# A change to a kernel

A Trainium2 kernel in raw Bass. Each change is traced through the code before it is run; then its result is given, and at the end why.

## The inputs

From the reference program:

~~~python
D_MODEL = 1024
BATCH = 1
SEQ = 256
DEPTH = 2
CHUNK = 64
Q_BLOCK = 128
CONV_DIM = D_MODEL // 2
CONV_WIDTH = 3
HG_HEADS = 4
HG_DK = 128
HG_DV = (D_MODEL // 2) // HG_HEADS
HG_FDIM = HG_HEADS * HG_DK
HG_WIDTH = HG_HEADS * HG_DV
SB_HEADS = 16
SB_HEAD_DIM = D_MODEL // SB_HEADS
SB_WIDTH = SB_HEADS * SB_HEAD_DIM
D_FF = 4 * D_MODEL
N_EVEN = (DEPTH + 1) // 2
N_ODD = DEPTH // 2
AB_IN = 3 * CONV_DIM + 2 * HG_FDIM + 2 * HG_WIDTH
AB_MIX = CONV_DIM + HG_WIDTH
AB_SPLITS = [CONV_DIM, 2 * CONV_DIM, 3 * CONV_DIM,
             3 * CONV_DIM + HG_FDIM, 3 * CONV_DIM + 2 * HG_FDIM,
             3 * CONV_DIM + 2 * HG_FDIM + HG_WIDTH]
EPS = 1e-6
SSM_GROUP = 16
N_GROUPS = D_MODEL // SSM_GROUP
SSM_STATE = 64
N_HEADS = 16
HEAD_DIM = D_MODEL // N_HEADS
ATTN_DIM = N_HEADS * HEAD_DIM
D_FF_2 = 4 * D_MODEL
N_A_LAYERS = DEPTH // 2
N_B_LAYERS = DEPTH - N_A_LAYERS
RMS_EPS = 1e-6
DT_MIN = 1e-3
DT_MAX = 1e-1
_drawn_inputs = setup_inputs
def setup_inputs(seed=0):
    out = dict(first_inputs(seed))
    for name, value in second_inputs(seed + 1).items():
        if name != "x":
            out[name + "_2"] = value
    return out
def setup_inputs(seed=0):
    import zlib
    import numpy as np
    out = dict(_drawn_inputs(seed))
    spreads = {}
    factors = {'norm_mix': 4.422,
     'norm_mlp': 20.273,
     'hg_norm': 64.0,
     'lb_logits': 6.332,
     'q_norm': 200.0,
     'k_norm': 200.0,
     'mix_norm_2': 60.011,
     'ssm_log_dt_2': 27.096,
     'ssm_a_re_2': 64.0,
     'ssm_a_im_2': 24.896,
     'ssm_b_re_2': 36.504,
     'ssm_b_im_2': 34.632,
     'ssm_c_re_2': 35.336,
     'ssm_c_im_2': 35.848,
     'kv_norm_2': 57.532,
     'mlp_norm_2': 31.239,
     'w_qkv': 5.119,
     'w_out_c': 5.06,
     'b_f_2': 7.678}
    for name, (base, spread) in spreads.items():
        noise = np.random.default_rng([zlib.crc32(name.encode()), seed]).standard_normal(out[name].shape)
        drawn = base * np.exp(spread * noise) if base else spread * noise
        out[name] = __import__('jax').numpy.asarray(drawn.astype(out[name].dtype))
    for name, factor in factors.items():
        out[name] = (out[name] * factor).astype(out[name].dtype)
    return out
~~~

## The kernel

This version passes the check below. Parts that the changes do not touch are left out, as marked.

~~~python
from contextlib import ExitStack
import numpy as np
import concourse.bass as bass
from concourse import mybir
F32 = mybir.dt.float32
F32R = mybir.dt.float32r
I32 = mybir.dt.int32
ALU = mybir.AluOpType
ACT = mybir.ActivationFunctionType
AX = mybir.AxisListType
P = 128
D = 1024
S = 256
KT = D // P
FF = 4 * D
CW = 2 * P
NB = S // P
EPS = 1e-6
UNITS = 6 * D // P
START_GROUPS = 4
ADA_COLS = 7 * 512 + P
MLP_CHUNKS = FF // CW
HG_HEADS = 4
HEADS = 16
HD = D // HEADS
ARENA = 24576
GROUPS = 64
GC = 16
# ... lines 29 to 31 left out
W = P + S
# ... lines 33 to 40 left out
Q_IN, Q_V0, Q_OUT0, Q_MLP0 = 0, 12, 14, 18
Q_QK, Q_V1, Q_OUT1, Q_MLP1 = 50, 58, 62, 66
# ... lines 43 to 46 left out
MLP_AT = (Q_MLP0, Q_MLP1, Q_MLP2, Q_MLP3)
# ... lines 48 to 51 left out
    def mark(self, *key):
        self.n += 1
        self.table[(self.name,) + key] = self.n
        return self.sem, 1
    def at(self, *key):
        return self.sem, self.table.get((self.name,) + key, 1)
    def last(self):
        return self.sem, self.n
# ... lines 60 to 65 left out
def write(nc, p, out, table):
    ctx = ExitStack()
    with ctx:
        pe, vec, act, pool, sp = nc.tensor, nc.vector, nc.scalar, nc.gpsimd, nc.sync
# ... lines 70 to 87 left out
        ident = sb("ident", [P, P])
        ones = sb("ones", [P, P])
        ones_h = sb("ones_h", [P, P])
        blk = sb("ones_blk", [P, P])
        eps16 = sb("eps_16th", [P, 1])
        eps = sb("eps", [P, 1])
# ... lines 94 to 96 left out
        rstd = sb("rstd", [P, S])
        gain = sb("gain", [P, KT])
        small = sb("small", [P, 64])
        arena = sb("arena", [P, ARENA])
# ... lines 101 to 103 left out
        ah = sb("mlp_hi", [P, 2 * S], F32R)
        al = sb("mlp_lo", [P, 2 * S], F32R)
        ptile = sb("params", [P, sum(w for _, w in PARAM_COLS)])
        PS = ctx.enter_context(nc.psum_tensor("PS", [P, 4096], F32))
        act_y = act_a
        par = {}
# ... lines 110 to 113 left out
        def bank(b, n=512):
            return PS[:, b * 512:b * 512 + n]
# ... lines 116 to 128 left out
        pool_step = signal("gpsimd_step")
        w_lo = signal("w_lo_ready")
        vec_mod = signal("modulation_ready")
        vec_norm = signal("vector_norm_step")
        vec_out = signal("vector_evacuated")
        vec_mlp = signal("vector_mlp_step")
        vec_mix = signal("vector_mixer_step")
        w_hi = signal("w_hi_ready")
        act_norm = signal("scalar_norm_step")
        ada_row = signal("ada_rows_copied")
        act_out = signal("scalar_evacuated")
        act_mlp = signal("scalar_mlp_step")
        act_mix = signal("scalar_mixer_step")
        w_used = signal("w_used")
# ... lines 143 to 146 left out
        pe_mix = signal("tensor_mixer_step")
# ... lines 148 to 151 left out
        u1, vt1, work1 = carve(16 * S, NB * D, ARENA - 16 * S - NB * D)
        qk1 = u1.rearrange("p (m t) -> p m t", m=16)
        vt1 = vt1.rearrange("p (b n) -> p b n", b=NB)
# ... lines 155 to 159 left out
        masks = [arena[:, ARENA - 1024 + n * P:ARENA - 1024 + (n + 1) * P] for n in range(8)]
# ... lines 161 to 205 left out
            pool.tensor_copy(masks[7], ident[:]).then_inc(*pool_step.mark("masks"))
# ... lines 207 to 225 left out
        def pe_group(g, row_bank=7):
            if g >= START_GROUPS + 1:
                pe.wait_ge(*ada_row.at(g - 1))
            for kh in range(2):
                t, here, n = ada_slot(g, kh)
                t = t.rearrange("p (a k n) -> p a k n", a=4, k=4)
                pe.wait_ge(here, 16 * n)
                for k in range(4):
                    for a in range(4):
                        m = pe.matmul(PS[32 * a:32 * a + 32, row_bank * 512:row_bank * 512 + P],
                                      cpad[:, 4 * kh + k, :], t[:, a, k, :], start=kh == 0 and k == 0,
                                      stop=kh == 1 and k == 3, skip_group_check=True, tile_position=(0, 32 * a))
                m.then_inc(*ada_read.mark(2 * (g - START_GROUPS) + kh))
        def act_rows(g, row_bank=7):
            act.wait_ge(*ada_read.at(2 * (g - START_GROUPS) + 1))
            if g >= 4:
                act.wait_ge(*ada_col.at(g - 4))
            act.activation(ada_rows[:, g % 4, :], bank(row_bank, P), ACT.Copy).then_inc(*ada_row.mark(g))
        def pe_columns(g, at=ADA_COLS):
            pe.wait_ge(*ada_row.at(g))
            pe.matmul(PS[:, at + 4 * g:at + 4 * g + 4], ada_rows[:, g % 4, :], ident[:, 0:97:32],
                      start=True, stop=True, skip_group_check=True).then_inc(*ada_col.mark(g))
        def vec_mod_add(a0, a1, at=ADA_COLS):
            vec.wait_ge(*ada_col.at(a1 // 4 - 1))
            vec.tensor_tensor(mod[:, a0:a1], PS[:, at + a0:at + a1], par["ada_b"][:, a0:a1],
                              ALU.add).then_inc(*vec_mod.mark(a1))
            vec.wait_ge(*vec_mod.last())
# ... lines 253 to 271 left out
        def pe_up(q, o_of, token_major=False, wide=False, first=None, apart=False, norm=None, free=False):
# ... lines 273 to 314 left out
        def half_bank(q, b=0):
            return lambda t: PS[:, (b + q % 2) * 512 + t * S:(b + q % 2) * 512 + (t + 1) * S]
        def pe_gemm(q0, n, evacuated, token_major=False, first=None, norm=None, after=None, free=False,
                    banks=None):
            for i in range(n):
# ... lines 320 to 322 left out
                pe_up(q, (banks or half_bank)(q), token_major, first=first if i == 0 else None,
                      norm=norm if i == 0 else None, free=free and i == n - 1)
                if after is not None and i in after:
                    after[i]()
        def act_copies(q0, n, dst, token_major=False, scale=None, before_last=None):
# ... lines 328 to 341 left out
        def vec_scaled(q0, n, dst, scale=None, before=None, after=None, b=0):
            for i in range(n):
# ... lines 344 to 347 left out
                vec.wait_ge(*w_used.at(q))
                o, z = dst[:, 2 * i:2 * i + 2, :], bank(b + q % 2).rearrange("p (a t) -> p a t", a=2)
                if scale is None:
                    m = vec.tensor_tensor(o, z, rstd2, ALU.mult)
                else:
                    m = vec.scalar_tensor_tensor(o, z, scale, rstd2, ALU.mult, ALU.mult)
# ... lines 354 to 363 stand in the diff
                for t in range(2):
                    tile = 2 * i + t
                    c = gate[:, tile:tile + 1] if gate is not None else one[:]
                    vec.scalar_tensor_tensor(x[:, tile, :], bank(q % 2)[:, t * S:(t + 1) * S], c,
                                             x[:, tile, :], ALU.mult, ALU.add).then_inc(
# ... lines 369 to 378 stand in the diff
            for k in range(KT):
                act_tile_hi(j, k, g, q0 + n - 1)
            for k in range(KT - per, KT):
                act_tile_square(j, k)
# ... lines 383 to 419 left out
        def split_of(j):
            return lambda k: act_norm.at(j, "hi", k), lambda k: vec_norm.at(j, "lo", k)
# ... lines 422 to 472 left out
        def pe_mlp(l, j, groups=None, between=None):
# ... lines 474 to 485 left out
            def down(q, c):
# ... lines 487 to 503 left out
                for i, (w, a) in enumerate(((wh, ah), (wh, al), (wl, ah))):
                    pe.wait_ge(*(act_mlp.at(l, c, "hi"), vec_mlp.at(l, c, "lo"), w_lo.at(q, 0))[i])
                    for kk in range(2):
# ... lines 507 to 510 left out
                        for n in range(KT):
                            m = pe.matmul(PS[:, n * S:(n + 1) * S], w[:, kk, n * P:(n + 1) * P],
                                          a[:, kk * S:(kk + 1) * S],
                                          start=c == 0 and kk == 0 and n % 2 == 0 and i == 0, stop=False,
                                          skip_group_check=True)
                m.then_inc(*w_used.mark(q))
            if l < 2:
                pe.wait_ge(*vec_norm.at(j, "shift lo"))
            up(q0, 0)
            for c in range(MLP_CHUNKS):
# ... lines 521 to 531 stand in the diff
            q0 = MLP_AT[l]
            def square(c):
                act.wait_ge(*vec_mlp.at(l, c, "evacuated"))
                if l < 2:
# ... lines 536 to 539 left out
                    act.wait_ge(*act_mlp.last())
# ... lines 541 to 549 left out
            for c in range(MLP_CHUNKS - 1):
# ... lines 551 to 553 left out
                if between is not None:
                    act_prep(q + 2)
                    square(c + 1)
# ... lines 557 to 564 stand in the diff
            split(MLP_CHUNKS - 1, q - 1)
            if q + 1 < TOTAL:
                act_prep(q + 1)
        def vec_mlp_program(l, j, between=None):
            q0 = MLP_AT[l]
            a2 = act_a[:].rearrange("p (a t) -> p a t", a=2)
            def evacuate(q, c):
                vec.wait_ge(*w_used.at(q))
# ... lines 573 to 602 left out
        def vec_mlp_end(l, j, gate, g=None):
# ... lines 604 to 737 left out
            def settle():
                vec.wait_ge(*vec_mix.last())
# ... lines 740 to 758 left out
        def vec_mixer0():
            lb, oml = small[:, 16:20], small[:, 20:24]
            def settle():
                vec.wait_ge(*vec_mix.last())
# ... lines 763 to 849 left out
            vec.wait_ge(*act_mix.at("hgrn root"))
            vec.reciprocal(kl[:, 0:S], kl[:, 0:S]).then_inc(*vec_mix.mark("hgrn rstd"))
            for h in range(HG_HEADS):
                vec.wait_ge(*pe_mix.at("hgrn spread", h))
                vec.tensor_tensor(heads(y_)[:, h, :], heads(y_)[:, h, :], hgrn_spread(h), ALU.mult).then_inc(
                    *vec_mix.mark("hgrn y", 4 + h))
            for m in range(4, 8):
# ... lines 857 to 877 stand in the diff
                act_prep(q + 1)
# ... lines 879 to 884 stand in the diff
                        act_wait_free(q, k)
                        act.activation(hh[:, k, :], xn[:, k, :], ACT.Identity, bias=shift[:, k:k + 1]).then_inc(
                            *act_norm.mark(2, "hi in full", k))
                if i < 8:
                    act.wait_ge(*vec_out.at(q))
# ... lines 890 to 905 stand in the diff
                        vec.scalar_tensor_tensor(hl[:, k, :], xn[:, k, :], shift[:, k:k + 1],
                                                 hh[:, k, :].bitcast(F32), ALU.add, ALU.subtract).then_inc(
                            *vec_norm.mark(2, "lo in full", k))
                if i < 8:
                    vec.wait_ge(*w_used.at(q))
                    b = qkv_bank(i, 0) + S
# ... lines 912 to 921 stand in the diff
            pe.matmul(o, vt[:, 0, h * HD:(h + 1) * HD], w_s0, start=True, stop=False, skip_group_check=True)
# ... lines 923 to 929 stand in the diff
            vec.wait_ge(*act_mix.at(name, "hi", pr))
# ... lines 931 to 1065 stand in the diff
            return t.rearrange("p (g c) -> p g c", g=GROUPS)
        def gic(t):
            return t.rearrange("p (g i c) -> p g i c", g=GROUPS, i=TAPS)
        to_out, toep, to_state = [arena[:, n * 8192:(n + 1) * 8192] for n in range(3)]
# ... lines 1070 to 1075 left out
        prod = adaf[:, 3072:4096]
        taps = prod
# ... lines 1078 to 1084 stand in the diff
        def act_ssm_steps():
            act.wait_ge(ssm_here, 48)
            act.activation(dt, ldt, ACT.Exp).then_inc(*act_mix.mark("ssm dt"))
        def act_ssm_rotations():
# ... lines 1089 to 1094 left out
        def vec_ssm_angles():
# ... lines 1096 to 1111 left out
            for part in (PI_A, PI_B, PI_C):
                vec.wait_ge(*vec_mix.last())
                vec.scalar_tensor_tensor(th, rn, -part, th, ALU.mult, ALU.add).then_inc(*vec_mix.mark())
            vec.wait_ge(*vec_mix.last())
# ... lines 1116 to 1118 left out
        def pool_settle():
            pool.wait_ge(*pool_step.last())
        def pool_inputs_to_states():
# ... lines 1122 to 1128 stand in the diff
            pool.memset(powr[0], 1.0)
            pool.memset(powi[0], 0.0).then_inc(*pool_step.mark())
# ... lines 1131 to 1156 left out
        TABLE_STEPS = 56
        def vec_table(n):
# ... lines 1159 to 1190 left out
            elif part == 0:
                vec.tensor_tensor(gic(to_out)[:, :, i, :], gc(cs), wide(powr[i + 1]), ALU.mult).then_inc(
                    *vec_mix.mark("table", n))
            elif part == 1:
                o = gic(to_out)[:, :, 7, :] if i < 7 else gc(csw)
                vec.tensor_tensor(o, gc(csw), wide(powi[i + 1]), ALU.mult).then_inc(*vec_mix.mark("table", n))
            else:
                o = gic(to_out)[:, :, 7, :] if i < 7 else gc(csw)
# ... lines 1199 to 1209 stand in the diff
                for n in range(8 * (c - 8), 8 * (c - 7)):
                    if n % 4 == 0 and c == 9:
                        pe.wait_ge(*act_mix.at("ssm taps", n // 4 - 2))
                    for a in range(4):
                        g = 4 * n + a
                        o = (6 + n // 4 % 2) * 512 + n % 4 * P
                        m = pe.matmul(PS[32 * a:32 * a + 32, o:o + P], xa_flat[:, g * GC:g * GC + 32],
                                      to_state[:, g * P:(g + 1) * P], start=True, stop=True, skip_group_check=True,
                                      tile_position=(0, 32 * a))
# ... lines 1219 to 1226 left out
            if 10 <= c <= 13:
                for n in range(4 * (c - 10), 4 * (c - 9)):
# ... lines 1229 to 1231 left out
                    else:
                        pe.wait_ge(*act_mix.at("ssm turned", n - 2))
                    for g in range(4):
                        m = pe.transpose(PS[:, b * 512 + g * P:b * 512 + (g + 1) * P],
# ... lines 1236 to 1241 stand in the diff
                    if c == 9:
                        act.wait_ge(*pe_mix.at("ssm taps", b - 2))
                    act.activation(tap_rows[:, b % 2 * 512:b % 2 * 512 + 512], bank(6 + b % 2), ACT.Copy).then_inc(
                        *act_mix.mark("ssm tap rows", b))
# ... lines 1246 to 1255 left out
        def pool_ssm_toeplitz():
# ... lines 1257 to 1261 left out
            for i in range(TAPS - 1):
                rows = (i + 1) * GC
# ... lines 1264 to 1406 left out
            def settle():
                vec.wait_ge(*vec_mix.last())
# ... lines 1409 to 1493 left out
        later, st = work2[:, 5 * W:5 * W + P], work2[:, 5 * W + P:5 * W + P + 32]
# ... lines 1495 to 1532 left out
            def settle():
                vec.wait_ge(*vec_mix.last())
# ... lines 1535 to 1562 left out
            def scores(h):
                po, pr = HD * (h % 2), h // 2
                if h >= 2:
                    pe.wait_ge(*act_mix.at("fox exp", h - 2))
                z = bank(h % 2)
                for c, w, b in ((0, P, 0), (P, S, 1)):
                    zb = z[:, c:c + w]
                    pe.matmul(zb, qk2[po:po + HD, pr, b * P:(b + 1) * P], qk2[po:po + HD, 8 + pr, 0:w],
                              start=True, stop=False, skip_group_check=True)
                    pe.matmul(zb, f_parts[po:po + 48, b * P:(b + 1) * P],
                              f_sel[po:po + 48, h:h + 1].to_broadcast([48, w]),
                              start=False, stop=False, skip_group_check=True)
                    pe.matmul(zb, f_sel[po:po + 48, 16 + h:17 + h].to_broadcast([48, P]), f_parts[po:po + 48, 0:w],
                              start=False, stop=False, skip_group_check=True)
                    m = pe.matmul(z[:, c + w - P:c + w], ident[:], later, start=False, stop=True,
                                  skip_group_check=True)
                m.then_inc(*pe_mix.mark("fox scores", h))
            def turned(h):
                wb = bank(2 + h % 2)
                pe.wait_ge(*vec_mix.at("fox scaled", h))
                if h >= 2:
                    pe.wait_ge(*act_mix.at("fox turned", h - 2))
                for c in (0, P, S):
                    m = pe.transpose(wb[:, c:c + P], we[h % 3][:, c:c + P], ident[:])
                m.then_inc(*pe_mix.mark("fox turned", h))
            def values(h):
                if h % 2 == 0 and h >= 4:
                    pe.wait_ge(*vec_mix.at("fox", "lo", h // 2 - 2))
                pe.wait_ge(*act_mix.at("fox turned", h))
                pe_attend_out("fox", h, fwt[h % 2][:, 0:S], fwt[h % 2][:, S:W], vt2)
# ... lines 1593 to 1685 left out
        gate1b, gate2b = mod[:, UNITS + 16:UNITS + 24], mod[:, UNITS + 40:UNITS + 48]
        SHIFTS = {1: mod[:, 24:32], 2: mod[:, UNITS:UNITS + 8], 3: mod[:, UNITS + 24:UNITS + 32]}
        NORMS = {1: gain, 2: gain, 3: gain,
# ... lines 1689 to 1696 left out
                w_here[q % 2], 16)
# ... lines 1698 to 1705 stand in the diff
                    sync_weights(g // 2)
# ... lines 1707 to 1719 left out
        def scalar_program():
# ... lines 1721 to 1735 left out
            act_mixer0()
# ... lines 1737 to 1752 stand in the diff
            act_ssm()
            act_glu()
            act_mlp_program(2, 5)
# ... lines 1756 to 1775 left out
        def vector_program():
# ... lines 1777 to 1792 left out
            vec_mod_add(16, 40)
            vec_gain(1, par["norm_mlp"][:, 0:KT], mod[:, 32:40])
# ... lines 1795 to 1809 stand in the diff
            vec_full(4, NORMS[4])
            vec_ssm()
            vec_glu(5, NORMS[5])
# ... lines 1813 to 1825 left out
        def tensor_program():
# ... lines 1827 to 1829 left out
            for g in range(START_GROUPS):
                pe_group(g, 2 + g)
                if g:
                    pe_columns(g - 1)
            pe_columns(START_GROUPS - 1)
# ... lines 1835 to 1844 stand in the diff
            pe_ssm()
            pe_gemm(Q_GLU, 8, vec_out.at, free=True, banks=lambda q: half_bank(q, 6),
                    first=(lambda k: act_mix.at("ssm hi", k), lambda k: vec_mix.at("ssm lo", k)))
# ... lines 1848 to 1892 left out
    both = lambda v: np.tile(v, 2)[:, None]
# ... lines 1894 to 1921 left out
~~~

## The check

Each version is built for the chip and then run in the instruction-level simulator with its race detector on. The run must end, and the outputs must be finite and agree with the reference within bounds. A version can fail by a data race, a semaphore race, a deadlock, NaN or inf, wrong values, a read of memory that it has not written, or a refusal by the build. The simulator fills memory that was never written with NaN and refuses most reads of bytes that still belong to an earlier tile. The race detector takes semaphore waits and drains, with what follows from them, as order. Queue order serves between TensorE's matmuls and transposes, except in the row-tile case below; on another engine it does not order a compute instruction's write after an earlier compute instruction's read, whatever the distance. It also counts as data races, when nothing orders them, two engines on one PSUM bank and 32-partition quadrant, reads included; two matmuls from different row tiles of one tiling mode into one bank and quadrant; and two Pool instructions in which different Q7 cores both read or both write the same 16 partitions, the cores being counted from each operand's start partition. A wait on an engine's compute instruction covers its earlier compute instructions. Most reads of SBUF or PSUM bytes last written under another tensor's name are refused, padding included.

## Change 1, to the kernel above

~~~diff
--- before.py
+++ after.py
@@ -354,10 +354,12 @@
                 m.then_inc(*vec_out.mark(q))
                 if after is not None and i in after:
                     after[i]()
-        def vec_residual(q0, j, gate, g):
+        def vec_residual(q0, j, gate, g, between=None):
             for i in range(4):
                 q = q0 + i
                 vec_prep(q + 1)
+                if between is not None and i in between:
+                    between[i]()
                 vec.wait_ge(*w_used.at(q))
                 if i == 3:
                     vec_tile_lo(j, 0, g)
@@ -369,10 +371,12 @@
                         *vec_norm.mark(j, "x", tile))
             for k in range(1, KT):
                 vec_tile_lo(j, k, g)
-        def act_residual(q0, j, g, n=4):
+        def act_residual(q0, j, g, n=4, between=None):
             per = KT // n
             for i in range(n):
                 act_prep(q0 + i + 1)
+                if between is not None and i in between:
+                    between[i]()
                 if i:
                     for k in range(per * (i - 1), per * i):
                         act_tile_square(j, k)
@@ -521,11 +525,10 @@
                 if c + 1 < MLP_CHUNKS:
                     up(q0 + 2 * c + 1, c + 1)
                 down(q0 + 2 * c + 2 if c + 1 < MLP_CHUNKS else q0 + 2 * c + 1, c)
-                if groups is not None and 1 <= c <= 14:
-                    if c % 2:
-                        pe_group(groups + c // 2)
-                    else:
-                        pe_columns(groups + c // 2 - 1)
+                if groups is not None and c - 1 in groups:
+                    pe_columns(groups[c - 1])
+                if groups is not None and c in groups:
+                    pe_group(groups[c])
                 if between is not None:
                     between(c)
         def act_mlp_program(l, j, groups=None, between=None):
@@ -557,8 +560,8 @@
                 else:
                     square(c + 1)
                     act_prep(q + 2)
-                if groups is not None and c % 2 and c <= 13:
-                    act_rows(groups + c // 2)
+                if groups is not None and c in groups:
+                    act_rows(groups[c])
                 if between is not None:
                     between(c)
             q = q0 + 2 * MLP_CHUNKS - 1
@@ -857,21 +860,66 @@
                 vec.wait_ge(*act_mix.at("hgrn hi", m))
                 vec.tensor_tensor(hl[:, m, :], heads(y_)[:, m - 4, :], hh[:, m, :].bitcast(F32),
                                   ALU.subtract).then_inc(*vec_mix.mark("hgrn lo", m))
+        MLP0_GROUPS = {1: 10, 3: 11, 5: 12, 7: 13, 9: 14, 11: 15, 12: 16, 13: 17}
+        QKV_GROUPS = {9: 18, 10: 19}
+        STICK_GROUPS = {0: 20, 2: 21, 4: 22, 6: 23}
         def qkv_bank(i, t):
             return (4 + 2 * (i % 2) + t) * 512
         def qkv_view(i):
+            if i >= 8:
+                return bank(4 + i % 2).rearrange("p (a n) -> p a n", a=2)
             return PS[:, 2048 + i % 2 * 1024:2048 + (i % 2 + 1) * 1024].rearrange("p (a n) -> p a n", a=2)[:, :, 0:S]
+        STRIPS_AT = {2: 0, 4: 1, 6: 2, 8: 3}
+        ROOT_AT = {3: 0, 5: 1, 7: 2, 9: 3}
+        RSTD_AT = {4: 0, 8: 1, 9: 2, 10: 3}
+        SPREAD_AT = {5: 0, 8: 1, 9: 2, 10: 3}
+        NORMED_AT = {6: 0, 9: 1, 10: 2, 11: 3}
+        def pair_of(n):
+            return qk1[:, 2 * n:2 * n + 2, :].rearrange("p m t -> p (m t)")
+        def head_sums(n):
+            return PS[:, 1024 + n * S:1024 + (n + 1) * S]
+        def pe_head_strips(n):
+            if n:
+                pe.wait_ge(*act_mix.at("stick root", n - 1))
+            for a in range(4):
+                pe.wait_ge(*act_mix.at("stick squares", 2 * n + a // 2))
+                m = pe.matmul(head_sums(n)[32 * a:32 * a + 32, :], blk[:, 0:P:4],
+                              head_sq[n % 2][:, a * S:(a + 1) * S], start=True, stop=True, skip_group_check=True,
+                              tile_position=(0, 32 * a))
+            m.then_inc(*pe_mix.mark("stick sums", n))
+        def pe_head_spread(n):
+            pe.wait_ge(*vec_mix.at("stick rstd", n))
+            if n:
+                pe.wait_ge(*vec_mix.at("stick qk normed", n - 1))
+            for a in (0, 2, 1, 3):
+                if a == 1:
+                    pe.wait_ge(*pe_mix.at("stick spread", n, 0))
+                m = pe.matmul(PS[:, a * S:(a + 1) * S], half_heads[32 * a:32 * a + 32, :],
+                              head_rs[n][32 * a:32 * a + 32, :], start=True, stop=True, skip_group_check=True,
+                              tile_position=(32 * a, 0))
+                if a >= 2:
+                    m.then_inc(*pe_mix.mark("stick spread", n, a - 2))
         def pe_qkv():
             pe.wait_ge(*vec_norm.at(2, "shift lo"))
             for i in range(12):
                 q = Q_QK + i
                 if i >= 2:
                     pe.wait_ge(*act_out.at(q - 2))
-                width = S + 2 if i < 8 else S
-                pe_up(q, lambda t: PS[:, qkv_bank(i, t):qkv_bank(i, t) + width], i >= 8, i < 8,
-                      {0: split_of(2), 8: (lambda k: act_norm.at(2, "hi in full", k),
-                                           lambda k: vec_norm.at(2, "lo in full", k))}.get(i),
-                      True, 2 if i == 0 else None, i == 7)
+                if i < 8:
+                    pe_up(q, lambda t: PS[:, qkv_bank(i, t):qkv_bank(i, t) + S + 2], wide=True,
+                          first=None if i else split_of(2), apart=True, norm=None if i else 2, free=i == 7)
+                else:
+                    pe_up(q, half_bank(q, 4), True,
+                          first=(lambda k: act_norm.at(2, "hi in full", k),
+                                 lambda k: vec_norm.at(2, "lo in full", k)) if i == 8 else None)
+                if i in STRIPS_AT:
+                    pe_head_strips(STRIPS_AT[i])
+                if i in SPREAD_AT:
+                    pe_head_spread(SPREAD_AT[i])
+                if i - 1 in QKV_GROUPS:
+                    pe_columns(QKV_GROUPS[i - 1])
+                if i in QKV_GROUPS:
+                    pe_group(QKV_GROUPS[i])
         def act_qkv(shift):
             for i in range(12):
                 q = Q_QK + i
@@ -879,6 +927,16 @@
                 if i == 0:
                     act_part(2)
                     act_root(2)
+                if i == 1:
+                    act.wait_ge(*w_used.at(Q_QK - 1))
+                    act.wait_ge(*pool_step.at("stick mask"))
+                    act.activation(ah[:, 0:P], ident[:], ACT.Copy)
+                    act.activation(ah[:, P:S], mask_f, ACT.Copy).then_inc(*act_mix.mark("stick mask"))
+                if i in ROOT_AT:
+                    n = ROOT_AT[i]
+                    act.wait_ge(*pe_mix.at("stick sums", n))
+                    act.activation(head_rs[n], head_sums(n), ACT.Sqrt, bias=eps[:]).then_inc(
+                        *act_mix.mark("stick root", n))
                 if i == 7:
                     for k in range(KT):
                         act.wait_ge(*vec_norm.at(2, "normed", k))
@@ -890,16 +948,36 @@
                     for t in range(2):
                         o = qk1[:, 2 * i + t, :]
                         m = act.activation(o, o, ACT.Identity, bias=shift_out(i)[:, t:t + 1])
+                    m.then_inc(*act_out.mark(q))
+                    if i >= 4:
+                        act.wait_ge(*pe_mix.at("stick sums", i // 2 - 2))
+                    act.wait_ge(*act_out.at(q))
+                    act.activation(head_sq[i // 2 % 2][:, i % 2 * 512:i % 2 * 512 + 512], pair_of(i),
+                                   ACT.Square).then_inc(*act_mix.mark("stick squares", i))
                 else:
                     act.wait_ge(*w_used.at(q))
-                    m = act.activation(vt1[:, :, (i - 8) * CW:(i - 7) * CW], qkv_view(i), ACT.Copy)
-                m.then_inc(*act_out.mark(q))
+                    act.activation(vt1[:, :, (i - 8) * CW:(i - 7) * CW], qkv_view(i), ACT.Copy).then_inc(
+                        *act_out.mark(q))
+                if i in QKV_GROUPS:
+                    act_rows(QKV_GROUPS[i])
         def vec_qkv(g, shift):
+            def settle():
+                vec.wait_ge(*vec_mix.last())
             for i in range(12):
                 q = Q_QK + i
                 vec_prep(q + 1)
                 if i == 0:
                     vec_rstd(2)
+                if i == 2:
+                    front, back = small[:, 50:51], small[:, 51:52]
+                    vec.tensor_reduce(front, ident[:].rearrange("p (n a c) -> p n a c", n=4, a=2)[:, :, 0, :], AX.XY,
+                                      ALU.add).then_inc(*vec_mix.mark())
+                    settle()
+                    vec.tensor_scalar(back, front, -1.0, 1.0, ALU.mult, ALU.add).then_inc(*vec_mix.mark())
+                    settle()
+                    for c, ind in ((0, front), (64, back)):
+                        vec.tensor_scalar(half_heads[:, c:c + 64], ones[:, 0:64], ind, float(D // 16), ALU.mult,
+                                          ALU.mult).then_inc(*vec_mix.mark())
                 if i == 7:
                     for k in range(KT):
                         vec.wait_ge(*act_norm.at(2, "hi in full", k))
@@ -912,10 +990,41 @@
                     vec.tensor_copy(shift_out(i), PS[:, b:b + 513:512])
                     vec.tensor_tensor(qk1[:, 2 * i:2 * i + 2, :], qkv_view(i), rstd2, ALU.mult).then_inc(
                         *vec_out.mark(q))
+                if i in NORMED_AT:
+                    n = NORMED_AT[i]
+                    vec.wait_ge(*pe_mix.at("stick spread", n, 1))
+                    for j in range(2):
+                        two = pair_of(2 * n + j)
+                        vec.scalar_tensor_tensor(two, two, par["q_norm"] if n < 2 else par["k_norm"], bank(j),
+                                                 ALU.mult, ALU.mult).then_inc(*vec_mix.mark("stick qk normed", n))
+                if i in RSTD_AT:
+                    n = RSTD_AT[i]
+                    vec.wait_ge(*act_mix.at("stick root", n))
+                    vec.reciprocal(head_rs[n], head_rs[n]).then_inc(*vec_mix.mark("stick rstd", n))
                 if i in (3, 4, 5, 6):
                     for k in (2 * i - 6, 2 * i - 5):
                         vec.scalar_tensor_tensor(xn[:, k, :], x[:, k, :], g[:, k:k + 1], rstd[:], ALU.mult,
                                                  ALU.mult).then_inc(*vec_norm.mark(2, "normed", k))
+        WA, WB = 6144, 16384
+        bt = [arena[:, WA + n * W:WA + (n + 1) * W] for n in range(4)]
+        om = [arena[:, WA + (4 + n) * W:WA + (5 + n) * W] for n in range(4)]
+        late = arena[:, WA + 8 * W:WA + 9 * W]
+        mask_f, half_heads = [arena[:, WA + 9 * W + n * P:WA + 9 * W + (n + 1) * P] for n in range(2)]
+        prs = [arena[:, WB + n * (W + 2):WB + (n + 1) * (W + 2)] for n in range(2)]
+        swt = [arena[:, WB + 800 + n * W:WB + 800 + (n + 1) * W] for n in range(4)]
+        head_rs = [arena[:, WB + 2400 + n * S:WB + 2400 + (n + 1) * S] for n in range(4)]
+        head_sq = [arena[:, 22528 + n * 1024:23552 + n * 1024] for n in range(2)]
+        def pe_pair_out(name, pr, wt, vt):
+            for b in range(NB):
+                for n in range(2):
+                    h = 2 * pr + n
+                    if b == 0:
+                        pe.wait_ge(*act_mix.at(name + " turned", h))
+                    o = PS[HD * n:HD * n + HD, (6 + pr % 2) * 512 + b * P:(6 + pr % 2) * 512 + S]
+                    w = wt[h % 4]
+                    m = pe.matmul(o, vt[:, b, h * HD:(h + 1) * HD], w[:, S:W] if b else w[:, 0:S], start=b == 0,
+                                  stop=b == 1, skip_group_check=True, tile_position=(0, HD * n))
+            m.then_inc(*pe_mix.mark(name, "out", pr))
         def pe_attend_out(name, h, w_s0, w_s1, vt):
             po, pr = HD * (h % 2), h // 2
             o = PS[po:po + HD, (6 + pr % 2) * 512:(6 + pr % 2) * 512 + S]
@@ -923,7 +1032,7 @@
             pe.matmul(o[:, P:S], vt[:, 1, h * HD:(h + 1) * HD], w_s1, start=False, stop=True,
                       skip_group_check=True).then_inc(*pe_mix.mark(name, "out", h))
         def act_pair_hi(name, pr):
-            act.wait_ge(*pe_mix.at(name, "out", 2 * pr + 1))
+            act.wait_ge(*pe_mix.at(name, "out", pr if name == "stick" else 2 * pr + 1))
             src = PS[:, (6 + pr % 2) * 512:(6 + pr % 2) * 512 + S]
             act.activation(hh[:, pr, :], src, ACT.Copy).then_inc(*act_mix.mark(name, "hi", pr))
         def vec_pair_lo(name, pr):
@@ -931,135 +1040,100 @@
             src = PS[:, (6 + pr % 2) * 512:(6 + pr % 2) * 512 + S]
             vec.tensor_tensor(hl[:, pr, :], src, hh[:, pr, :].bitcast(F32), ALU.subtract).then_inc(
                 *vec_mix.mark(name, "lo", pr))
-        bt = [work1[:, n * W:(n + 1) * W] for n in (0, 1, 2)]
-        om = [work1[:, n * W:(n + 1) * W] for n in (3, 4)]
-        ST0 = 5 * W
-        prs = [work1[:, ST0 + n * (W + 2):ST0 + (n + 1) * (W + 2)] for n in (0, 1)]
-        ST1 = ST0 + 2 * (W + 2)
-        swt = [work1[:, ST1 + n * W:ST1 + (n + 1) * W] for n in (0, 1)]
-        late, keep = rstd, work1[:, ST1 + 2 * W:ST1 + 3 * W]
-        sq2 = [work1[:, 0:512], work1[:, 512:1024]]
-        rs2 = [work1[:, 1024:1536], work1[:, 1536:2048]]
-        def pair_of(n):
-            return qk1[:, 2 * n:2 * n + 2, :].rearrange("p m t -> p (m t)")
         def pool_stick():
-            pool.wait_ge(*vec_mix.at("stick masks begun"))
-            pool.affine_select(out=late[:, P:S], in_=late[:, P:S], compare_op=ALU.is_ge, fill=0.0,
-                               base=0, pattern=[[1, P]], channel_multiplier=-1)
-            for c in (0, S):
-                m = pool.affine_select(out=keep[:, c:c + P], in_=keep[:, c:c + P], compare_op=ALU.is_ge,
-                                       fill=0.0, base=-1, pattern=[[1, P]], channel_multiplier=-1)
-            m.then_inc(*pool_step.mark("stick masks"))
+            pool.wait_ge(*vec_norm.at(2, "x", 0))
+            pool.memset(mask_f, -1e30).then_inc(*pool_step.mark())
+            pool.wait_ge(*pool_step.last())
+            pool.affine_select(out=mask_f, in_=mask_f, compare_op=ALU.is_ge, fill=0.0, base=0, pattern=[[1, P]],
+                               channel_multiplier=-1).then_inc(*pool_step.mark("stick mask"))
+        def diagonal(z):
+            return z.rearrange("p (a b) -> p a b", b=S)[:, :, 0:P]
         def pe_stick(side):
-            for n in range(8):
-                pe.wait_ge(*act_mix.at("stick squares", n))
-                if n >= 2:
-                    pe.wait_ge(*act_mix.at("stick root", n - 2))
-                pe.matmul(bank(2 + n % 2), blk[:], sq2[n % 2], start=True, stop=True).then_inc(
-                    *pe_mix.mark("stick sums", n))
-            pe.wait_ge(*vec_mix.at("stick qk normed", 7))
-            def scores(h):
-                n, po, pr = h % 2, HD * (h % 2), h // 2
-                if h >= 2:
-                    pe.wait_ge(*act_mix.at("stick om", h - 2))
-                else:
-                    pe.wait_ge(*act_mix.at("stick root", 7))
-                z = bank(n)
-                pe.matmul(z[:, 0:P], qk1[po:po + HD, pr, 0:P], qk1[po:po + HD, 8 + pr, 0:P], start=True,
-                          stop=True, skip_group_check=True)
-                pe.matmul(z[:, P:W], qk1[po:po + HD, pr, P:S], qk1[po:po + HD, 8 + pr, :], start=True,
-                          stop=True, skip_group_check=True).then_inc(*pe_mix.mark("stick scores", h))
-            def turned(h):
-                wb = bank(2 + h % 2)
-                pe.wait_ge(*vec_mix.at("stick weights", h))
-                if h >= 2:
-                    pe.wait_ge(*vec_mix.at("stick turned", h - 2))
-                for c in (0, P, S):
-                    m = pe.transpose(wb[:, c:c + P], bt[h % 3][:, c:c + P], ident[:])
-                m.then_inc(*pe_mix.mark("stick turned", h))
-            def values(h):
-                if h % 2 == 0 and h >= 4:
-                    pe.wait_ge(*vec_mix.at("stick", "lo", h // 2 - 2))
-                pe.wait_ge(*vec_mix.at("stick turned", h))
-                pe_attend_out("stick", h, swt[h % 2][:, 0:S], swt[h % 2][:, S:W], vt1)
-            for step in range(HEADS + 3):
-                if step < HEADS:
+            lower, later = ah[:, 0:P], ah[:, P:S].unsqueeze(1).to_broadcast([P, 2, P])
+            def scores(pr):
+                if pr == 0:
+                    pe.wait_ge(*vec_mix.at("stick qk normed", 3))
+                    pe.wait_ge(*act_mix.at("stick mask"))
+                for c, w, b in ((0, P, 0), (P, S, 1)):
+                    for n in range(2):
+                        if pr and c == 0:
+                            pe.wait_ge(*act_mix.at("stick om", 2 * pr - 2 + n))
+                        rows = slice(HD * n, HD * n + HD)
+                        pe.matmul(bank(n)[:, c:c + w], qk1[rows, pr, b * P:(b + 1) * P], qk1[rows, 8 + pr, 0:w],
+                                  start=c == 0, stop=False, skip_group_check=True)
+                for n in range(2):
+                    pe.matmul(diagonal(bank(n)), lower, later, start=False, stop=True,
+                              skip_group_check=True).then_inc(*pe_mix.mark("stick scores", 2 * pr + n))
+            def turned(pr):
+                for n in range(2):
+                    h = 2 * pr + n
+                    pe.wait_ge(*vec_mix.at("stick weights", h))
+                    if pr:
+                        pe.wait_ge(*act_mix.at("stick turned", h - 2))
+                    for c in (0, P, S):
+                        m = pe.transpose(bank(2 + n)[:, c:c + P], bt[h % 4][:, c:c + P], ident[:])
+                    m.then_inc(*pe_mix.mark("stick turned", h))
+            def values(pr):
+                if pr >= 2:
+                    pe.wait_ge(*vec_mix.at("stick", "lo", pr - 2))
+                pe_pair_out("stick", pr, swt, vt1)
+            for step in range(KT + 2):
+                if step < KT:
                     scores(step)
                 if step in side:
                     side[step]()
-                if 2 <= step <= HEADS + 1:
-                    turned(step - 2)
-                if step >= 3:
-                    values(step - 3)
+                if 1 <= step <= KT:
+                    turned(step - 1)
+                if step >= 2:
+                    values(step - 2)
         def act_stick(side):
-            act.wait_ge(*act_out.last())
-            for n in range(8):
-                if n >= 2:
-                    act.wait_ge(*pe_mix.at("stick sums", n - 2))
-                act.activation(sq2[n % 2], pair_of(n), ACT.Square).then_inc(*act_mix.mark("stick squares", n))
-                act.wait_ge(*pe_mix.at("stick sums", n))
-                if n >= 2:
-                    act.wait_ge(*vec_mix.at("stick qk normed", n - 2))
-                act.activation(rs2[n % 2], bank(2 + n % 2), ACT.Sqrt, bias=eps[:]).then_inc(
-                    *act_mix.mark("stick root", n))
-            act.wait_ge(*vec_mix.at("stick qk normed", 7))
-            for step in range(HEADS + 3):
-                if step < HEADS:
-                    h = step
-                    n = h % 2
-                    act.wait_ge(*pe_mix.at("stick scores", h))
-                    if h >= 3:
-                        act.wait_ge(*pe_mix.at("stick turned", h - 3))
-                    if h >= 2:
-                        act.wait_ge(*vec_mix.at("stick weights", h - 2))
-                    act.activation(bt[h % 3], bank(n)[:, 0:W], ACT.Sigmoid, scale=HD ** -0.5)
-                    act.activation(om[n], bank(n)[:, 0:W], ACT.Sigmoid, scale=-HD ** -0.5).then_inc(
-                        *act_mix.mark("stick om", h))
+            for step in range(KT + 2):
+                if step < KT:
+                    for h in (2 * step, 2 * step + 1):
+                        act.wait_ge(*pe_mix.at("stick scores", h))
+                        if h >= 4:
+                            act.wait_ge(*pe_mix.at("stick turned", h - 4))
+                            act.wait_ge(*vec_mix.at("stick weights", h - 4))
+                        z = bank(h % 2)[:, 0:W]
+                        act.activation(bt[h % 4], z, ACT.Sigmoid, scale=HD ** -0.5)
+                        act.activation(om[h % 4], z, ACT.Sigmoid, scale=-HD ** -0.5).then_inc(
+                            *act_mix.mark("stick om", h))
+                if 1 <= step <= KT:
+                    for h in (2 * step - 2, 2 * step - 1):
+                        act.wait_ge(*pe_mix.at("stick turned", h))
+                        if h >= 4:
+                            act.wait_ge(*pe_mix.at("stick", "out", h // 2 - 2))
+                        act.activation(swt[h % 4], bank(2 + h % 2)[:, 0:W], ACT.Copy).then_inc(
+                            *act_mix.mark("stick turned", h))
                 if step in side:
                     side[step]()
-                if step >= 3 and step % 2 == 0:
-                    act_pair_hi("stick", (step - 4) // 2)
+                if step >= 2:
+                    act_pair_hi("stick", step - 2)
         def vec_stick(side):
-            vec.wait_ge(*act_out.at(Q_OUT1 - 1))
-            vec.memset(late[:, 0:P], 0.0)
-            vec.memset(late[:, P:S], 1.0)
-            vec.memset(keep, 1.0).then_inc(*vec_mix.mark("stick masks begun"))
-            for n in range(8):
-                g = par["q_norm"] if n < 4 else par["k_norm"]
-                vec.wait_ge(*act_mix.at("stick root", n))
-                vec.reciprocal(rs2[n % 2], rs2[n % 2]).then_inc(*vec_mix.mark())
+            def settle():
                 vec.wait_ge(*vec_mix.last())
-                vec.scalar_tensor_tensor(pair_of(n), pair_of(n), g, rs2[n % 2], ALU.mult, ALU.mult).then_inc(
-                    *vec_mix.mark("stick qk normed", n))
-            vec.wait_ge(*vec_mix.last())
+            vec.memset(late, 0.0).then_inc(*vec_mix.mark())
+            settle()
+            vec.memset(late[:, P - 1:P], 1.0)
             for n in (0, 1):
-                vec.memset(prs[n][:, P:P + 1], 1.0)
-                vec.memset(prs[n][:, W + 1:W + 2], 1.0).then_inc(*vec_mix.mark())
-            vec.wait_ge(*pool_step.at("stick masks"))
-            for step in range(HEADS + 3):
-                if step < HEADS:
-                    h, q = step, prs[step % 2]
-                    o = om[step % 2]
-                    vec.wait_ge(*act_mix.at("stick om", h))
-                    vec.tensor_tensor_scan(q[:, 0:P][:, ::-1], o[:, 0:P][:, ::-1], late[:, P:S][:, ::-1], 1.0,
-                                           ALU.mult, ALU.max).then_inc(*vec_mix.mark())
-                    vec.tensor_tensor_scan(q[:, P + 1:W + 1][:, ::-1], o[:, P:W][:, ::-1], late[:, ::-1], 1.0,
-                                           ALU.mult, ALU.max).then_inc(*vec_mix.mark())
-                    vec.wait_ge(*vec_mix.last())
-                    vec.tensor_tensor(bt[h % 3][:, 0:P], bt[h % 3][:, 0:P], q[:, 1:P + 1], ALU.mult)
-                    vec.tensor_tensor(bt[h % 3][:, P:W], bt[h % 3][:, P:W], q[:, P + 2:W + 2],
-                                      ALU.mult).then_inc(*vec_mix.mark("stick weights", h))
+                vec.memset(prs[n][:, W:W + 1], 1.0).then_inc(*vec_mix.mark())
+            settle()
+            for step in range(KT + 2):
+                if step < KT:
+                    for h in (2 * step, 2 * step + 1):
+                        vec.wait_ge(*act_mix.at("stick om", h))
+                        if step:
+                            vec.wait_ge(*vec_mix.at("stick weights", h - 2))
+                        vec.tensor_tensor_scan(prs[h % 2][:, 0:W][:, ::-1], om[h % 4][:, ::-1], late[:, ::-1], 1.0,
+                                               ALU.mult, ALU.max).then_inc(*vec_mix.mark("stick later", h))
+                    for h in (2 * step, 2 * step + 1):
+                        vec.wait_ge(*vec_mix.at("stick later", h))
+                        vec.tensor_tensor(bt[h % 4], bt[h % 4], prs[h % 2][:, 1:W + 1], ALU.mult).then_inc(
+                            *vec_mix.mark("stick weights", h))
                 if step in side:
                     side[step]()
-                if 2 <= step <= HEADS + 1:
-                    h = step - 2
-                    vec.wait_ge(*pe_mix.at("stick turned", h))
-                    if h >= 2:
-                        vec.wait_ge(*pe_mix.at("stick", "out", h - 2))
-                    vec.tensor_tensor(swt[h % 2], bank(2 + h % 2)[:, 0:W], keep, ALU.mult).then_inc(
-                        *vec_mix.mark("stick turned", h))
-                if step >= 3 and step % 2 == 0:
-                    vec_pair_lo("stick", (step - 4) // 2)
+                if step >= 2:
+                    vec_pair_lo("stick", step - 2)
         def wide(t):
             return t.unsqueeze(2).to_broadcast([P, GROUPS, GC])
         def gc(t):
@@ -1078,7 +1152,6 @@
         def act_ssm_load():
             w0 = GROUPS * 3
             act.wait_ge(*vec_mod.at(96))
-            act.wait_ge(*vec_mix.at("stick qk normed", 7))
             act.dma_start(adaf[:, 26 * 64:29 * 64], p["ssm_in"][:, 0:w0]).then_inc(ssm_here, 16)
             act.dma_start(arena[:, 10240:12288], p["ssm_in"][:, w0:w0 + 2048]).then_inc(ssm_here, 16)
             act.dma_start(xa_flat, p["ssm_in"][:, w0 + 2048:w0 + 4096]).then_inc(ssm_here, 16)
@@ -1122,7 +1195,7 @@
             pool.wait_ge(*act_mix.at("ssm rotation"))
             pool.wait_ge(ssm_here, 48)
             pool.wait_ge(*vec_mix.at("stick", "lo", 7))
-            pool.wait_ge(*pe_mix.at("stick", "out", 15))
+            pool.wait_ge(*pe_mix.at("stick", "out", 7))
             lr, li = powr[1], powi[1]
             gtt(lr, er, co, ALU.mult)
             gtt(li, er, si, ALU.mult)
@@ -1199,11 +1272,13 @@
                 vec.tensor_tensor(gic(to_out)[:, :, i, :], gic(to_out)[:, :, i, :], o, ALU.subtract).then_inc(
                     *vec_mix.mark("table", n))
         def vec_ssm_tables(c, place):
-            for n in ((4 * c,) if place == 0 else (4 * c + 1, 4 * c + 2, 4 * c + 3)):
-                if n < TABLE_STEPS:
-                    vec_table(n)
+            if c == 0:
+                return
+            for n in ((4 * c - 4,) if place == 0 else (4 * c - 3, 4 * c - 2, 4 * c - 1)):
+                vec_table(n)
         tap_rows = adaf[:, 2048:3072]
         def pe_ssm_taps(c):
+            c -= 1
             if c == 8:
                 pe.wait_ge(*vec_mix.at("table", 31))
             if c in (8, 9):
@@ -1236,6 +1311,7 @@
                                          to_state[:, (4 * n + g) * P:(4 * n + g + 1) * P], ident[:])
                     m.then_inc(*pe_mix.mark("ssm turned", n))
         def act_ssm_taps(c):
+            c -= 1
             if c in (8, 9):
                 for b in (2 * (c - 8), 2 * (c - 8) + 1):
                     act.wait_ge(*pe_mix.at("ssm tap rows", b))
@@ -1698,8 +1774,8 @@
         def sync_program():
             sp.dma_start(par["c"], p["params"][:, 0:KT]).then_inc(par_here, 16)
             groups = {2: [4], 4: [5], 7: [6], 10: [7], 13: [8], 14: [9]}
-            groups |= {Q_MLP0 + 2 + 4 * n: [10 + n] for n in range(7)}
-            groups |= {Q_OUT1: [17], Q_OUT1 + 1: list(range(18, 24))}
+            groups |= {Q_MLP0 + 2 * c: [g] for c, g in MLP0_GROUPS.items()}
+            groups |= {Q_V1: [18], Q_V1 + 2: [19], Q_OUT1: [20], Q_OUT1 + 1: [21, 22, 23]}
             for g in range(START_GROUPS):
                 sync_group(g)
                 if g % 2:
@@ -1737,16 +1813,15 @@
             act.wait_ge(*vec_norm.at(1, "gain"))
             act_shift_hi(1, SHIFTS[1])
             act_residual(Q_OUT0, 1, NORMS[1])
-            act_mlp_program(0, 1, groups=10)
+            act_mlp_program(0, 1, groups=MLP0_GROUPS)
             act.wait_ge(*vec_norm.at(2, "gain"))
             act_shift_hi(2, SHIFTS[2])
             act_mlp_end(2, NORMS[2])
             act_qkv(SHIFTS[2])
-            side = {2 * n: (lambda n=n: act_rows(17 + n, 4)) for n in range(7)}
-            act_stick(side | {14: act_ssm_load, 16: act_ssm_steps, 18: act_ssm_rotations})
+            act_stick({c: (lambda g=g: act_rows(g, 4)) for c, g in STICK_GROUPS.items()} | {9: act_ssm_load})
             act.wait_ge(*vec_norm.at(3, "gain"))
             act_shift_hi(3, SHIFTS[3])
-            act_residual(Q_OUT1, 3, NORMS[3])
+            act_residual(Q_OUT1, 3, NORMS[3], between={1: act_ssm_steps, 2: act_ssm_rotations})
             act_mlp_program(1, 3, between=act_ssm_taps)
             act.wait_ge(*pool_step.at("toeplitz"))
             act_full(4)
@@ -1795,15 +1870,15 @@
             vec_shift_lo(1, SHIFTS[1])
             vec_residual(Q_OUT0, 1, gate1, NORMS[1])
             vec_mlp_program(0, 1)
-            vec_mod_add(40, 68)
+            vec_mod_add(40, 72)
             vec_gain(2, par["norm_mix"][:, KT:2 * KT], mod[:, UNITS + 8:UNITS + 16])
             vec_shift_lo(2, SHIFTS[2])
             vec_mlp_end(0, 2, gate2, NORMS[2])
             vec_qkv(NORMS[2], SHIFTS[2])
-            vec_stick({13: lambda: vec_mod_add(68, 96, 5 * 512), 17: vec_ssm_angles})
+            vec_stick({0: lambda: vec_mod_add(72, 80), 8: lambda: vec_mod_add(80, 96, 5 * 512)})
             vec_gain(3, par["norm_mlp"][:, KT:2 * KT], mod[:, UNITS + 32:UNITS + 40])
             vec_shift_lo(3, SHIFTS[3])
-            vec_residual(Q_OUT1, 3, gate1b, NORMS[3])
+            vec_residual(Q_OUT1, 3, gate1b, NORMS[3], between={2: vec_ssm_angles})
             vec_mlp_program(1, 3, between=vec_ssm_tables)
             vec.wait_ge(*pool_step.at("toeplitz"))
             vec_mlp_end(1, 4, gate2b)
@@ -1835,10 +1910,10 @@
             pe_mixer0()
             pe_gemm(Q_OUT0, 4, added(1, Q_OUT0),
                     first=(lambda k: act_mix.at("hgrn hi", k), lambda k: vec_mix.at("hgrn lo", k)), free=True)
-            pe_mlp(0, 1, groups=10)
+            pe_mlp(0, 1, groups=MLP0_GROUPS)
             pe_qkv()
-            pe_stick({2 * n + t: (lambda n=n, t=t: pe_columns(17 + n, 5 * 512) if t else pe_group(17 + n, 4))
-                      for n in range(7) for t in range(2)})
+            pe_stick({c: (lambda g=g: pe_group(g, 4)) for c, g in STICK_GROUPS.items()}
+                     | {c + 1: (lambda g=g: pe_columns(g, 5 * 512)) for c, g in STICK_GROUPS.items()})
             pe_gemm(Q_OUT1, 4, added(3, Q_OUT1), first=mixed_of("stick"), free=True)
             pe_mlp(1, 3, between=pe_ssm_taps)
             pe_full(4)
~~~

### Trace

1. The hunks in order.
 - `vec_residual`, `act_residual`: new `between` hooks.
 - `pe_mlp`, `act_mlp_program`: `groups` becomes a dict from chunk to group.
 - Q/K projection: head sums in banks 2 and 3 through four column tiles, `head_rs`, `head_sq`, spread matmuls through four row tiles into banks 0 and 1; V in banks 4 and 5; groups 18 and 19 on bank 7.
 - `act_qkv`, `vec_qkv`: mask copies into `ah`, squares, roots, reciprocals, normalisation.
 - Arena map: WA=6144, WB=16384. `pe_pair_out`; the stick phase by pairs; Pool builds `mask_f`.
 - SSM tables and taps shift by one chunk; DMA groups, mod ranges and side hooks move.

2. Arena layout. W=384. `u1` covers 0..4095 (16*256); `vt1` 4096..6143 (2*1024); work starts at 6144. `bt` 6144..7679, `om` 7680..9215, `late` 9216..9599, `mask_f` 9600..9727, `half_heads` 9728..9855. The SSM load writes 10240..12287, clear of these. `prs` 16384..17155 (2*386), `swt` 17184..18719, `head_rs` 18784..19807, `head_sq` 22528..24575. The `masks` occupy 23552..24575, the second `head_sq` slot; their readers are in mixer 0, long before. All SBUF, all inside ARENA.

3. Group schedule. MLP0 at chunk 1: `pe_group(10)`, at c=2 columns(10), then 3:11 ... 11:15; c=12: columns(15), group(16); c=13: columns(16), group(17); c=14: columns(17). `act_rows(g)` waits `ada_col.at(g-4)`. `pe_group(g)` waits `ada_row.at(g-1)`: at c=12 rows 15 were copied in Scalar chunk 11. Bank 7 holds `ADA_COLS` at 3584+128=3712 onwards and group rows at 3584..3711. Columns for g=17: 3712+68..72. `pe_group`'s first `start` clears only written bits, not data. The down projection uses `PS[:, n*S]`, n to 7, banks 0 to 3. Bank 7 conflicts: `act_rows` reads after `ada_read`, `pe_columns` after `ada_row`; the next group after columns by queue. Then `vec_mod_add(40, 72)` waits `ada_col.at(17)`; the PE access to bank 7 that follows is group 18 at i=9 of QKV. Is Vector's read of bank 7 done by then? `pe_qkv` waits `vec_norm.at(2,"shift lo")`, marked later on Vector, hence ordered. Sound.

4. QKV banks. For i<8, pair i%2 of banks 4,5 / 6,7. i=7 uses banks 6 and 7. i=8 uses bank 4, previous reader i=6, waited `act_out.at(q-2)`. `act_out` for i=6 follows Vector's `vec_out`, whose reading of PSUM (`shift_out` copy, scaled tensor_tensor) is done; the Scalar work is on SBUF. i=9 uses bank 5: bank 5 was last read for i=6 too (t=1), fine. Group 18 at i=9, bank 7: last used i=7; i=9 waits `act_out.at(Q_QK+7)`. Then `act_rows(18)` after i=9. At i=10: columns(18) waits `ada_row(18)`, then group 19. At i=11 columns(19). Columns written at 3712+72..79, read by `vec_mod_add(72,80)` in stick step 0, which waits `ada_col.at(19)`. Does another PE write into bank 7 during that read? `pe_pair_out` for pair 1 uses bank 7 (6+pr%2).

5. Does that pair-1 write race with the read? `values(1)` runs at PE step 3 and waits `act_mix "stick turned"` for h=2,3; Scalar's copy follows `pe turned` for h=2,3, which waits `vec_mix "stick weights"` at 2,3, marked on Vector in step 1 after the step-0 side. Vector's `vec_mod_add` ends with `vec.wait_ge(*vec_mod.last())`, so ordered.

6. Stick groups: rows in bank 4, columns from `5*512`, that is 2560+80..95 for 20..23, all in bank 5; group 20 at step 0 writes bank 4. Who reads bank 4 last? V i=10, bank 4 (half_bank uses q%2; Q_QK=50 even). Scalar copies i=10 into `vt1`. At PE step 0, before `pe_group(20,4)`, is `act_out.at(Q_QK+10)` waited? `pe_group` waits `ada_row.at(19)`, marked in `act_rows(19)` at i=10, after `act_out` for i=10 on the same engine; a wait covers earlier ones. Closed. Columns at step 1 write bank 5, last read for i=11: `pe_columns(20)` waits `ada_row(20)`, in the Scalar stick step 0, later than i=11. Values reading `vt1` follow Scalar's later marks. Closed. Last: group 23 at 6, columns at 7, Vector adds at 8.

7. Head strips. `qk1` normalisation is `pair_of(2n+j)`. `pe_head_strips(n)` at i=2,4,6,8 waits squares 2n, 2n+1; at i=2, n=0 needs squares 0 and 1, from Scalar trips 0 and 1, earlier than PE's trip 2 needs? Scalar i=1 awaits `vec_out` of i=1, which follows w_used of PE i=1, done. For i=4 n=1: squares 2,3. Squares i>=4 wait sums `i//2-2`: i=4 needs sums 0, marked at PE i=2. Fine. Banks: sums n at 1024+256n: banks 2 (n=0,1), 3 (n=2,3). Strips for n=1 write bank 2 while Scalar reads n=0: waited by root n-1. Four column tiles in one bank and different quadrants, same row tile: legal. Moving operand K=128 partitions, output M=32 from `blk[:,0:P:4]`. `blk` is block ones of width 64, presumably scaled; columns 0,4,...,124: outputs 0..15 belong to head 0, 16..31 to head 1. `half_heads` then must select: row r of strip a, columns 0..63 from rows with r<16, columns 64..127 from r>=16. `front` is the reduction of `ident` viewed n=4,a=2,c=16, a=0: 1 for rows r%32<16. Correct. Spread value: 16 equal rows times D//16=64: sum would be 1024*rstd.

8. Scaling question: is that 64 factor right? Old code used `blk` output + `eps` sqrt reciprocal directly, so rs was the final factor. The new sum over 16 rows needs 1/16. If `float(D // 16)` uses D=1024, the factor is 64, total 1024. But `ones` may hold 1/D (mean matrix for RMS): then 64/1024 = 1/16. With `ones` at 1/D, exactly the wanted 1/16; the line that fills `ones` is left out, yet `D // 16` can only be meant against 1/D, and `eps16` and `ones_h` beside it fit. Consistent.

9. Spread. Row tiles a=0..3, K=32; a writes PS a*256: a=0,1 in bank 0, a=2,3 in bank 1. Order 0,2,1,3; before a=1, PE waits `"stick spread", n, 0`, which is marked at a=2 with a-2=0. That wait covers earlier matmuls (a=0). Then a=3 into bank 1 after a=2 done. a=1 and a=2 done; all different row tiles in one bank separated. Next spread n+1's a=0 after n's a=1, a=3: PE waits `qk normed n-1`, which follows `spread(n-1,1)`, covering both. `.at("stick qk normed", n)`: `mark` is called twice under one key, so the table holds the later. Closed. First spread at i=5: banks 0 and 1 previously the MLP output; Vector's `vec_mlp_end` read them before `vec_norm` marks and normed; `rstd 0` is later. Bank-2/3 strips: likewise, `pe_norm` sums in QKV's norm=2 sit in an unseen bank; step 10 considers.

10. RSTD on Vector at i=4 waits root 0, Scalar i=3. NORMED_AT i=6 waits spread 0, PE i=5. i=8: RSTD 1 waits root 1 (Scalar 5); PE i=8 SPREAD 1. At PE i=8 strips 3 wait root 2, Scalar i=7, and squares 6,7. Scalar i=7: squares 7 need sums 1; root at Scalar 7 needs sums 2, PE i=6. Vector i=9: NORMED 1, then RSTD 2 waits root 2. PE i=9 SPREAD 2 waits rstd 2 and normed 1. Vector i=10 NORMED 2, RSTD 3 waits root 3, Scalar i=9, which needs sums 3 at PE i=8. Vector i=11 NORMED 3 waits PE i=10's spread 3, which waits normed 2 from Vector i=10: there NORMED precedes RSTD 3, so no cycle. PE i=8 before strips needs hi/lo in full from Scalar/Vector i=7. No deadlock.

11. Does normalisation race with squares? Squares of pairs 2n,2n+1 precede sums; normed n follows. `shift_out` writes are elsewhere. Bias add on `qk1` waits `vec_out`; `act.wait_ge(act_out.at(q))` precedes the Square. Closed.

12. `ah` mask: `lower`=ah[:,0:P]=identity, F32R; mask is -1e30 exact? -1e30 rounded by F32R is still hugely negative. `mask_f` keep where column>=row? pattern +1*j - p >= 0 keeps -1e30 for j>=p, 0 elsewhere: keys j>=query p are masked, strict causal. Sigmoid(-huge)=0, om=sigmoid(+huge)=1. `diagonal` over bank width 512 reshaped b=256: columns 0..127 and 256..383; diagonals for block 0 at 0..127 and block 1 at P+128=256..383. Correct. Unmasked additions are zero. `ah` is free: waits `w_used.at(Q_QK-1)`. MLP1 rewrites `ah` after stick.

13. Scan. One scan over 384 reversed, `late` zero except column 127 = 1. state=max(om*state, late). Starting at column 383 to 128 then 127: forced to max(.,1)=1, giving prs[127]=1. In the old code `late` 1s on the masked half, where om is 1. Row-block 0 columns 0..127: column 127 is always masked (j>=p), om=1, so reset to 1 is exact. Weights use prs[:,1:W+1]: for column 127 needs prs[128], which is block 1's value, finite; bt there is 0. Column 383 reads prs[384]=1. Correct. Block 1 initial 1. `prs` writes of scan h wait weights h-2.

14. Scores. For n=0,1 heads at partitions 0..63 and 64..127 are different row tiles, into banks 0 and 1: separate banks, safe. Next c writes bank n from the same row tile, fine. Then `lower` matmul, K=128, full array, into bank n after 64-row matmuls: a different tiling mode, queue order serving. First scores: `qk normed 3` covers Vector's reads of banks 0,1. The `start` at c==0 clears the bank, later ones overwrite where clear. Next pair waits om 2pr-2+n, Scalar's last reader. `rows` of 64 use F32 operands; `lower` F32R with `later` F32R. Closed.

15. `pe_pair_out`: w_s1 was applied to o[:,P:S] with start=False; new: b=0 covers 0..255 with w[:,0:S], b=1 covers columns 128..255 with w[:,S:W]. start=b==0 for n=0 clears quadrants 0,1, for n=1 quadrants 2,3. Different column tiles, same bank: legal. Waits "turned" at b==0 for both. Bank reuse: lo(pr-2), following hi. `swt` overwrite waits out h//2-2. Turned banks 2,3 first use: `pr==0` has no wait; Scalar root 3 (bank 3) is before Vector rstd 3, covered through `qk normed`. Closed.

16. `bt` overwritten at h>=4: waits PE turned h-4 and Vector weights; `om` read by scan h-4, covered. Pool: `mask_f` at 9600 written after `vec_norm(2,"x",0)`; what in the arena used 9600 before? Mixer 0, finished. `half_heads` and `head_sq` likewise.

17. Scalar `act_ssm_load` moved to step 9; it writes adaf 1664..1855, while `adaf` holds ada weights: `vec_mod.at(96)`, Vector step 8, follows all group reads. Arena 10240 not in use. `act_ssm_steps` at between 1, rotations at 2; Vector angles at 2 before its waits; Scalar rotations wait on angles. Vector residual i=2 hook precedes its `w_used` and needs only "ssm dt". Scalar i=2 hook waits for Vector angles; Vector x marks i=1 need PE and the `w_hi` that Scalar marks in its own trip 1, before that hook. No cycle. `th`, `rn` locations are unseen.

18. Tables: c=1..14 gives n=0..55, all 56. Taps c-1: table 31 arrives at chunk 8 while PE needs it at c=9; PE's tap use of c-1 up to 13 at chunk 14, act at chunk ≤14; `act_mlp_program` runs `between` for c<15. The tap banks 6 and 7 are as before. `pool "stick out" 7` is key pr 7, correct. DMA groups: `Q_MLP0+2c`; 17 at Q_MLP0+26; 18 at 58, 19 at 60, 20 at 62, 21..23 at 63. `sync_group` slot waits sit in unseen lines.

19. Forecast: no step fails. Riskiest is the row-tiled spread into banks 0 and 1, closed by `pe.wait_ge(*pe_mix.at("stick spread", n, 0))`; the residual doubt is the unseen fill of `ones`, the norm bank, and the slot lines. The version is forecast to pass.

Verdict before the run: it passes the check (chance of passing: 66 in 100).

### Result

The version passed the check. It also gave the right result on a Trainium2 chip.

## Why change 1 passed

A near version failed with a data race:

~~~text
PsumBankConflict: PSUM bank conflict (core 0): PE WRITE(PS) and the earlier DVE READ(PS) both use PSUM bank 7, partitions 0-31, and nothing orders them: the earlier instruction is DVE instruction #395 and engine PE is only synchronized with DVE instructions through #394.
Prior Instruction I-3638 : DVE TensorTensor wait:S[ada_columns]>=20 out=[dt.float32@mod_set+72:[[96, 128], [1, 8]]] in=[dt.float32@PS_set+3784:[[4096, 128], [1, 8]], dt.float32@params_set+80:[[223, 128], [1, 8]]] op=AluOpType.add  update:S[modulation_ready]++1
[cut]
~~~

From that version to this one:

~~~diff
--- before.py
+++ after.py
@@ -1876,5 +1876,5 @@
             vec_mlp_end(0, 2, gate2, NORMS[2])
             vec_qkv(NORMS[2], SHIFTS[2])
-            vec_stick({2: lambda: vec_mod_add(72, 80), 8: lambda: vec_mod_add(80, 96, 5 * 512)})
+            vec_stick({0: lambda: vec_mod_add(72, 80), 8: lambda: vec_mod_add(80, 96, 5 * 512)})
             vec_gain(3, par["norm_mlp"][:, KT:2 * KT], mod[:, UNITS + 32:UNITS + 40])
             vec_shift_lo(3, SHIFTS[3])
~~~

The place that could most easily break is PSUM bank 7. `vec_mod_add(72, 80)` reads columns 3784 to 3791 there, and the next TensorE writer of that bank is `pe_pair_out` for `pr` 1, which uses `(6 + pr % 2) * 512` and runs in `values(1)` at TensorE step 3.

Before that write TensorE passes `turned(2)`, which waits for `"stick weights"` 4 and 5, marked in Vector step 2. `values` adds a Vector wait only from `pr >= 2`. Vector's `side[step]()` stands after the weights of its step. At step 2 the read therefore follows everything TensorE has waited for. That is the near version's message: TensorE synchronized through DVE #394, and the read is #395 (`out` is `mod` from 72, 8 wide). The printed part of the message does not name the write; likely it is `pe_pair_out` for pair 1.

With key 0 the read precedes the weights of step 1. The waits for those weights in `turned(1)`, at TensorE step 2, then cover it, since a wait on an engine's compute instruction covers its earlier compute instructions. The rule comes from the message and the check, and the Trainium skill agrees: two engines on one bank and quadrant at once collide, whatever the columns.

The trace in hindsight. The forecast was right. Step 5 decided it: `"stick weights"` of heads 2 and 3 follow the step-0 read. Step 19 ranked the spread as riskiest, while the near failure was this read.

Step 3, "the PE access to bank 7 that follows is group 18 at i=9": `qkv_bank(1, 1)` is 3584, so trip 1 already writes bank 7; the wait on `"shift lo"` covers it too. Step 3, "3712+68..72": group 17 fills 68 to 71. Step 9, "step 10 considers": step 10 never takes up the norm bank. Step 9, "a=1 and a=2 done": the wait on `"stick spread", n, 0` covers `a` 0 and 2, not `a` 1, which the wait precedes; `a` 1 writes bank 0, so `a` 3 in bank 1 needs only `a` 2. Step 13, "where om is 1": the old scores carry no mask, so in the old code `om` was not forced to 1 there; the new mask matmul does that.

Step 8 guessed the fill of `ones`; steps 2 and 16 assumed mixer 0's readers, and step 17 the rotations' waits. The pass settles the `ones` scale and the orders for this run.

To carry over. To carry over, when a PSUM read is hung on a step of a software pipeline, find the next access to that bank and quadrant by each other engine, reads included, and check that it is ordered behind the read by a wait, direct or through another engine, on the read itself, a compute instruction issued after it or an explicit drain after it, or by what follows from such waits and drains.
